# A change to a kernel

A Trainium2 kernel in Tile. Each change is traced through the code before it is run; then its result is given, and at the end why.

## The inputs

From the reference program:

~~~python
D_MODEL = 1024
BATCH = 1
SEQ = 512
DEPTH = 2
CTX_LEN = 256
GRID_W = 64
A_WIDTH = 512
A_GROUPS = 4
CHUNK = 128
B_HEADS = 8
B_QK_DIM = 64
B_V_DIM = 2 * B_QK_DIM
B_WIDTH = B_HEADS * B_V_DIM
QK_COLS = 2 * B_HEADS * B_QK_DIM
Q_BLOCK = 128
ROPE_THETA = 10000.0
C_WIDTH = 512
CONV_W = 3
N_BRANCH = 3
D_FF = 2816
EPS = 1e-6
A_U = 0
A_V = A_U + A_WIDTH
B_Q = A_V + A_WIDTH
B_K = B_Q + QK_COLS
B_V = B_K + QK_COLS
C_IN = B_V + B_WIDTH
GATE = C_IN + 3 * C_WIDTH
IN_COLS = GATE + N_BRANCH * D_MODEL
kernel_name = 'hybrid_sgu_diffattn_shortconv_dit'
_drawn_inputs = setup_inputs
def setup_inputs(seed: int = 0) -> dict:
    key = jax.random.key(seed)
    ks = jax.random.split(key, 32)
    D = D_MODEL
    def nrm(k, shape, scale):
        return jax.random.normal(k, shape, jnp.float32) * scale
    return {
        'x': nrm(ks[0], (BATCH, SEQ, D), 1.0),
        'c': nrm(ks[1], (BATCH, D), 1.0),
        'ctx': nrm(ks[2], (BATCH, CTX_LEN, D), 1.0),
        'c_ctx': nrm(ks[3], (D,), 1.0),
        'ada_w': nrm(ks[4], (DEPTH, D, 6 * D), 0.5 * D ** -0.5),
        'ada_b': nrm(ks[5], (DEPTH, 6 * D), 0.02),
        'norm1_g': 1.0 + nrm(ks[6], (DEPTH, D), 0.02),
        'norm2_g': 1.0 + nrm(ks[7], (DEPTH, D), 0.02),
        'w_in': nrm(ks[8], (DEPTH, D, IN_COLS), D ** -0.5),
        'sgu_ln_g': 1.0 + nrm(ks[9], (DEPTH, A_WIDTH), 0.02),
        'sgu_w': nrm(ks[10], (DEPTH, A_GROUPS, CHUNK, CHUNK), CHUNK ** -0.5),
        'sgu_b': 1.0 + nrm(ks[11], (DEPTH, A_GROUPS, CHUNK), 0.02),
        'q_norm_g': 1.0 + nrm(ks[12], (DEPTH, B_QK_DIM), 0.02),
        'k_norm_g': 1.0 + nrm(ks[13], (DEPTH, B_QK_DIM), 0.02),
        'lam_q1': nrm(ks[14], (DEPTH, B_QK_DIM), 0.1),
        'lam_k1': nrm(ks[15], (DEPTH, B_QK_DIM), 0.1),
        'lam_q2': nrm(ks[16], (DEPTH, B_QK_DIM), 0.1),
        'lam_k2': nrm(ks[17], (DEPTH, B_QK_DIM), 0.1),
        'subln_g': 1.0 + nrm(ks[18], (DEPTH, B_V_DIM), 0.02),
        'conv_w': nrm(ks[19], (DEPTH, CONV_W, C_WIDTH), CONV_W ** -0.5),
        'w_br_a': nrm(ks[20], (DEPTH, A_WIDTH, D), A_WIDTH ** -0.5),
        'w_br_b': nrm(ks[21], (DEPTH, B_WIDTH, D), B_WIDTH ** -0.5),
        'w_br_c': nrm(ks[22], (DEPTH, C_WIDTH, D), C_WIDTH ** -0.5),
        'w_out': nrm(ks[23], (DEPTH, D, D), D ** -0.5),
        'ffn_up': nrm(ks[24], (DEPTH, D, 2 * D_FF), D ** -0.5),
        'ffn_conv_w': nrm(ks[25], (DEPTH, CONV_W, 2 * D_FF), CONV_W ** -0.5),
        'ffn_conv_b': nrm(ks[26], (DEPTH, 2 * D_FF), 0.02),
        'ffn_down': nrm(ks[27], (DEPTH, D_FF, D), D_FF ** -0.5),
    }
def setup_inputs(seed=0):
    import zlib
    import numpy as np
    out = dict(_drawn_inputs(seed))
    spreads = {}
    factors = {'norm1_g': 4.613,
     'norm2_g': 17.838,
     'sgu_ln_g': 50.845,
     'sgu_b': 50.054,
     'q_norm_g': 32.15,
     'k_norm_g': 27.687,
     'lam_q1': 3.558,
     'lam_k1': 11.266,
     'lam_q2': 3.613,
     'lam_k2': 4.852,
     'subln_g': 200.0,
     'ffn_conv_b': 21.031}
    for name, (base, spread) in spreads.items():
        noise = np.random.default_rng([zlib.crc32(name.encode()), seed]).standard_normal(out[name].shape)
        drawn = base * np.exp(spread * noise) if base else spread * noise
        out[name] = __import__('jax').numpy.asarray(drawn.astype(out[name].dtype))
    for name, factor in factors.items():
        out[name] = (out[name] * factor).astype(out[name].dtype)
    return out
~~~

## The kernel

This version passes the check below. Parts that the changes do not touch are left out, as marked.

~~~python
import math
from contextlib import ExitStack
from itertools import islice
import numpy as np
import concourse.bass as bass
import concourse.tile as tile
from concourse import mybir
from concourse.masks import make_identity
F32 = mybir.dt.float32
F32R = mybir.dt.float32r
I32 = mybir.dt.int32
AF = mybir.ActivationFunctionType
ALU = mybir.AluOpType
AX = mybir.AxisListType
PSUM = bass.MemoryType.PSUM
DRAM = bass.MemoryType.DRAM
NL, NC, T, D = 512, 256, 768, 1024
# ... lines 18 to 30 left out
def weave(*gens):
    act = [[g, 0.0, float(tot)] for g, tot in gens]
    while act:
        act.sort(key=lambda e: e[1] / e[2])
        e = act[0]
        try:
            e[1] += next(e[0])
        except StopIteration:
            act.remove(e)
class Stream:
    def __init__(self, nc, dram, pool, rbufs, sbufs):
# ... lines 42 to 44 left out
        self.keys, self.loaded, self.split = [], 0, 0
# ... lines 46 to 50 left out
            t = self.pool.tile([128, 1024], F32, tag="wraw", bufs=self.rbufs, name="wraw")
# ... lines 52 to 54 left out
    def split_to(self, n):
        n = min(n, N_HALF)
        while self.split < n:
            i = self.split
# ... lines 59 to 62 left out
            self.nc.scalar.copy(hi, raw)
            self.lo_eng.tensor_tensor(lo, raw, hi.bitcast(F32), ALU.subtract)
            self.hl[i] = (hi, lo)
            self.split += 1
# ... lines 67 to 78 left out
        self.nc, self.dram, self.pool, self.bufs, self.limit = nc, dram, pool, bufs, 0
# ... lines 80 to 89 left out
        self.pool, self.bufs = pool, bufs
# ... lines 91 to 97 left out
class Net:
# ... lines 99 to 102 left out
    def rsqrt(self, pool, v, n, tag):
        y = pool.tile([128, n], F32, tag=tag + "y", bufs=1, name="rsy")
        t = pool.tile([128, n], F32, tag=tag + "t", bufs=1, name="rst")
        nv = pool.tile([128, n], F32, tag=tag + "n", bufs=1, name="rsn")
        self.rsqrt_in(y, v, t, nv)
        return y
    def rsqrt_in(self, y, v, t, nv):
        nc = self.nc
        nc.vector.tensor_scalar(y.bitcast(I32), v.bitcast(I32), 1, None, ALU.logical_shift_right)
        nc.vector.tensor_scalar(y.bitcast(I32), y.bitcast(I32), -1, 0x5F3759DF, ALU.mult, ALU.add)
        nc.vector.tensor_scalar(nv, v, -0.5, None, ALU.mult)
        for _ in range(3):
            nc.vector.tensor_tensor(t, y, y, ALU.mult)
            nc.vector.tensor_tensor(t, t, nv, ALU.mult)
            nc.vector.scalar_tensor_tensor(y, t, 1.5, y, ALU.add, ALU.mult)
    def split(self, hi, lo, x):
        self.nc.scalar.copy(hi, x)
        self.nc.vector.tensor_tensor(lo, x, hi.bitcast(F32), ALU.subtract)
    def gemm(self, w, ks, xs, segs, pss, c0=0, first=True, last=True):
# ... lines 122 to 124 left out
        for i, k in enumerate(ks):
# ... lines 126 to 129 left out
            for (o, m, _), ps in zip(segs, pss):
                nc.tensor.matmul(ps[:, :m], lhsT=hh, rhs=xh[:, o:o + m], start=st, stop=False)
                nc.tensor.matmul(ps[:, :m], lhsT=hh, rhs=xl[:, o:o + m], start=False, stop=False)
            for (o, m, _), ps in zip(segs, pss):
                nc.tensor.matmul(ps[:, :m], lhsT=hl, rhs=xh[:, o:o + m], start=False, stop=sp)
    def fm(self, key, ks=None, xs=None, segs=None, w=None, c0=0, ahead=True):
        segs = segs or self.segs
        w = w or self.ws.take(*key)
        pss = [self.mm.tile([128, 512], F32, tag="mm", name="mm") for _ in segs]
# ... lines 139 to 147 left out
    def ada_fin(self, cols, l, n):
        for s, c in enumerate(cols):
            self.nc.vector.tensor_tensor(self.mod[l][s][:, 4 * n:4 * n + 4], c,
                                         self.pc[l][:, PC_ADAB + 4 * n:PC_ADAB + 4 * n + 4], ALU.add)
    def ada_pe(self, l, n):
        nc = self.nc
        ps = self.ad.tile([128, 512], F32, tag="ad", name="ad")
# ... lines 155 to 164 left out
        nc.scalar.copy(rows, ps[0:2, :])
        yield 1000
        def fin():
            pt = self.ad.tile([128, 512], F32, tag="ad", name="ad")
            for i in range(4):
                nc.tensor.transpose(pt[:, 2 * i:2 * i + 2], rows[:, i * 128:(i + 1) * 128], self.ident[0:2, 0:2])
            pv = pt[:, 0:8].rearrange("p (i s) -> p s i", s=2)
            self.ada_fin([pv[:, s, :] for s in range(2)], l, n)
        yield fin
    def ada_dve(self, l, n):
# ... lines 175 to 177 left out
        for q in range(8):
# ... lines 179 to 181 left out
            for s in range(ns):
                sc = self.silu[:, q, s:s + 1]
                if q == 0:
                    nc.vector.tensor_scalar(acc[s], raw, sc, None, ALU.mult)
                else:
                    nc.vector.scalar_tensor_tensor(acc[s], raw, sc, acc[s], ALU.mult, ALU.add)
# ... lines 188 to 190 left out
        def fin():
            pt = self.ad.tile([128, 512], F32, tag="ad", name="ad")
            for s in range(ns):
                for i in range(4):
                    nc.tensor.matmul(pt[:, 4 * s + i:4 * s + i + 1], lhsT=acc[s][:, i * 128:(i + 1) * 128],
                                     rhs=self.ones[:, 0:1], start=True, stop=True)
            self.ada_fin([pt[:, 4 * s:4 * s + 4] for s in range(ns)], l, n)
        yield fin
    def ada_chunks(self, f, lst):
        pend = None
        for l, n in lst:
            for i, r in enumerate(f(l, n)):
                if pend and i == 1:
                    pend()
                    pend = None
                if callable(r):
                    pend = r
                else:
                    yield r
        if pend:
            pend()
        yield 500
# ... lines 213 to 217 left out
    def scales_set(self, sc, l, which, c0=0, c1=8):
        g = (PC_N1, PC_N2)[which]
        for s, (a, _) in enumerate(sc):
            self.nc.vector.scalar_tensor_tensor(a[:, c0:c1], self.mod[l][s][:, 24 * which + 8 + c0:24 * which + 8 + c1],
                                                1.0, self.pc[l][:, g + c0:g + c1], ALU.add, ALU.mult)
    def sq_acc(self, pool, k, x, o, m):
# ... lines 224 to 228 left out
        else:
            s = pool.tile([128, T], F32, tag="nsq", bufs=2, name="nsq")
            nc.scalar.activation(s[:, o:o + m], x, AF.Square)
            nc.vector.tensor_tensor(self.acc[:, o:o + m], self.acc[:, o:o + m], s[:, o:o + m], ALU.add)
    def norm_stat(self, o, m):
        nc = self.nc
        nb = m // 128
        ps = self.ad.tile([128, 512], F32, tag="ad", name="st")
        for b in range(nb):
            nc.tensor.matmul(ps[:, b:b + 1], lhsT=self.acc[:, o + b * 128:o + (b + 1) * 128],
                             rhs=self.ones[:, 0:1], start=True, stop=True)
        v = self.small.tile([128, nb], F32, tag=f"nv{nb}", bufs=2, name="nv")
        nc.vector.tensor_scalar(v, ps[:, 0:nb], 1.0 / D, EPS, ALU.mult, ALU.add)
        return self.rsqrt(self.small, v, nb, f"n{nb}")
    def norm_rows(self, dst, r, m):
        nc = self.nc
        ps = self.ad.tile([128, 512], F32, tag="ad", name="st")
        for b in range(m // 128):
            nc.tensor.matmul(ps[:, b * 128:(b + 1) * 128], lhsT=r[:, b:b + 1].to_broadcast([128, 128]),
                             rhs=self.ident, start=True, stop=True)
        nc.scalar.copy(dst, ps[:, :m])
    def norm_h(self):
        self.h = []
        for k in range(8):
            hh = self.slots.tile([128, T], F32R, tag=f"H{2 * k}", name="hh")
            hl = self.slots.tile([128, T], F32R, tag=f"H{2 * k + 1}", name="hl")
            self.h.append((hh, hl))
    def norm_apply(self, tmp, sc, xs, rb, seg, cut=8):
        nc = self.nc
        o, m, s = seg
        a, b = sc[s]
        def scaled(k):
            t = tmp()[:, :m]
            nc.vector.scalar_tensor_tensor(t, xs[k], a[:, k:k + 1], rb, ALU.mult, ALU.mult)
            return t
        t = None
        for k in range(8):
# ... lines 266 to 269 left out
            nc.vector.scalar_tensor_tensor(hl, t, b[:, k:k + 1], hh.bitcast(F32), ALU.add, ALU.subtract)
            t = t1
            yield
    def halves(self, pkeys, segs, evac):
        ws, pss = [], []
        def step(k, part, which=None):
            o = part[0]
            for i, key in enumerate(pkeys):
# ... lines 278 to 283 left out
                if len(pss[i]) == j:
                    pss[i].append(self.mm.tile([128, 512], F32, tag="mm", name="mm"))
# ... lines 286 to 297 left out
    def startup(self, xp, xt, load_x, pkeys, evac):
# ... lines 299 to 304 left out
        ada = self.ada_chunks(self.ada_pe, [(0, 0), (0, 2)])
        for k in range(8):
            next(ada)
            if len(xt) < 8:
                load_x()
            next(ada)
            for o, m, _ in (pa, pb):
# ... lines 312 to 316 left out
        for _ in ada:
            pass
        self.ws.split_to(2)
        sc = self.scales(0, 0)
        self.scales_set(sc, 0, 0, 0, 4)
# ... lines 322 to 328 left out
        ga, gb = (self.norm_apply(tmp, sc, [x[:, o:o + m] for x in xt], rb[:, o:o + m], (o, m, s), 4)
                  for o, m, s in (pa, pb))
        g1 = self.ada_chunks(self.ada_dve, [(0, 1)])
        g3 = self.ada_chunks(self.ada_pe, [(0, 3)])
        next(ga)
        for k in range(4):
            for _ in range(2):
                next(g1)
                next(g3)
            if k < 3:
                next(ga)
# ... lines 340 to 342 left out
        next(g3)
        for k in range(4):
            next(gb)
        for q in (g1, g3):
            for _ in q:
                pass
        self.scales_set(sc, 0, 0, 4, 8)
        next(ga)
        for k in range(4):
            step(k, pb)
        for k in range(4, 8):
            step(k, pa)
            next(ga if k < 7 else gb)
        for k in range(4, 8):
            if k > 4:
                next(gb)
# ... lines 359 to 364 left out
    def boundary(self, pool, l, which, xt, pkeys, segs, evac, tail, xb=None, tmpb=None):
        parts = self.parts()
        (ao, am, _), (bo, bm, _) = parts
        sc = self.scales(l, which)
        self.scales_set(sc, l, which)
# ... lines 370 to 379 left out
        for i, w in enumerate(ws):
            ps = self.mm.tile([128, 512], F32, tag="mm", name="mm")
            self.gemm(w, ks, xs, [parts[0]], [ps])
            resid(m0 + i, parts[0], ps)
        for i, w in enumerate(ws):
            ps = self.mm.tile([128, 512], F32, tag="mm", name="mm")
# ... lines 386 to 395 left out
        ga = self.norm_apply(tmp, sc, xa, rb[:, ao:ao + am], parts[0])
        next(ga)
        for k in range(8):
# ... lines 399 to 402 left out
            if k < 7:
                next(ga)
# ... lines 405 to 411 left out
        gb = self.norm_apply(tmp if both else tmpb, sc, [x[:, bo:bo + bm] for x in xt] if both else xb, rbb, parts[1])
        if both:
            for k in range(8):
                next(gb)
# ... lines 416 to 420 left out
    def attn_load(self, l):
        nc = self.nc
        rl = self.slots.tile([128, T], F32, tag="A7", name="rl")
        nc.gpsimd.dma_start(rl[:, 0:RW_N], self.d["rows"][l:l + 1, :].to_broadcast([128, RW_N]))
        cs = self.slots.tile([128, T], F32, tag="B0", name="cs")[:, 0:512].rearrange("p (i b c) -> p i b c", i=2, b=4)
        nc.gpsimd.dma_start(cs, self.d["rope"])
        return rl, cs
    def attn_setup(self, l, pool, rl, cs):
        nc = self.nc
        row = rl[:, 0:RW_N]
# ... lines 431 to 433 left out
        nc.vector.tensor_scalar(row[:, RW_QG:RW_QG + 64], row[:, RW_QG:RW_QG + 64], -0.125, None, ALU.mult)
        nc.vector.tensor_scalar(row[:, RW_QS:RW_QS + 64], row[:, RW_QS:RW_QS + 64], -0.125, None, ALU.mult)
        nc.vector.tensor_copy(self.gqk, row[:, 0:128].rearrange("p (q c) -> p q c", q=2))
        for i, (tab, r0) in enumerate(((self.cosg, RW_QG), (self.sing, RW_QS))):
            for q in range(2):
                for a in range(2):
                    nc.vector.tensor_tensor(
                        tab[:, q].rearrange("p (b a) c -> p b a c", a=2)[:, :, a, :], cs[:, i],
                        row[:, r0 + 64 * q:r0 + 64 * q + 64].unsqueeze(1).to_broadcast([128, 4, 64]), ALU.mult)
        lt = rl[:, 512:640].rearrange("p (i c) -> p i c", i=2)
        lam = row[:, RW_LAM:RW_LAM + 256].rearrange("p (i s c) -> p i s c", i=2, s=2)
        nc.vector.tensor_tensor(lt, lam[:, :, 0, :], lam[:, :, 1, :], ALU.mult)
        ls = pool.tile([128, 2], F32, tag="ls", name="ls")
        nc.vector.tensor_reduce(ls, lt, AX.X, ALU.add)
# ... lines 448 to 450 left out
        nc.vector.tensor_scalar(self.neglam, ls[:, 1:2], ls[:, 0:1], -lam_init, ALU.subtract, ALU.add)
    def qk_proj(self, l, h, pool, st):
# ... lines 453 to 455 left out
        zs = pool.tile([128, 2, 6, 128], F32, tag="zs", bufs=1, name="zs")
        ss = pool.tile([128, 3, 8], F32, tag="ss", bufs=1, name="ss")
        def stats(c):
            q0 = 0 if l == 0 or c < 2 else 1
            sq = pool.tile([128, 2, 256], F32, tag="rt", bufs=2, name="sq")
            nc.scalar.activation(sq[:, q0:], zs[:, q0:, 2 * c:2 * c + 2, :].rearrange("p q b c -> p q (b c)"), AF.Square)
            nc.vector.tensor_reduce(ss[:, c, 4 * q0:], sq[:, q0:].rearrange("p q (s c) -> p (q s) c", c=64), AX.X, ALU.add)
        for b in range(6 if l == 0 else 4):
            ps = self.mm.tile([128, 512], F32, tag="mm", name="mm")
# ... lines 465 to 474 left out
            if b == 5:
                self.ws.ahead()
            nc.scalar.copy(zs[:, :, b, :], ps[:, :256].rearrange("p (q c) -> p q c", q=2))
            if b % 2:
                stats(b // 2)
            yield 1300
        if l == 1:
            ps = self.mm.tile([128, 512], F32, tag="mm", name="mm")
            for k in range(8):
                hi, lo = (wa, wb)[k // 4]
                c = (k % 4) * 256 + 128
                hh, hl = self.h[k]
                nc.tensor.matmul(ps[:, :256], lhsT=hi[:, c:c + 128], rhs=hh[:, 512:768], start=(k == 0), stop=False)
                nc.tensor.matmul(ps[:, :256], lhsT=hi[:, c:c + 128], rhs=hl[:, 512:768], start=False, stop=False)
                nc.tensor.matmul(ps[:, :256], lhsT=lo[:, c:c + 128], rhs=hh[:, 512:768], start=False, stop=(k == 7))
                if k == 3:
                    yield 1300
# ... lines 492 to 504 stand in the diff
        ssf = st["ss"].rearrange("p c s -> p (c s)")
        if l == 1:
            nc.vector.memset(ssf[:, 16:20], 1.0)
        nc.vector.tensor_scalar(ssf, ssf, 1.0 / QD, EPS, ALU.mult, ALU.add)
        st["r"] = self.rsqrt(pool, ssf, 24, "qk")
    def qk_rope(self, l, c, pool, st):
        nc = self.nc
        q0 = 0 if l == 0 or c < 2 else 1
        nq = 2 - q0
        zn = st["zs"][:, q0:, 2 * c:2 * c + 2, :].rearrange("p q b (a e) -> p q (b a) e", a=2)
        rr = st["r"][:, 8 * c + 4 * q0:8 * c + 8].rearrange("p (q s) -> p q s", q=nq)
        nc.vector.tensor_tensor(zn, zn, rr.unsqueeze(3).to_broadcast([128, nq, 4, 64]), ALU.mult)
        yt = pool.tile([128, 2, 4, 64], F32, tag="ry", bufs=2, name="ry")
        y = yt[:, q0:]
        if c < 2:
            t2 = pool.tile([128, 2, 4, 64], F32, tag="rt", bufs=2, name="rt")
            cg, sg = self.cosg[:, :, 4 * c:4 * c + 4, :], self.sing[:, :, 4 * c:4 * c + 4, :]
            nc.vector.tensor_tensor(t2[:, :, :, 0:32], zn[:, :, :, 32:64], sg[:, :, :, 0:32], ALU.mult)
            nc.vector.tensor_tensor(t2[:, :, :, 32:64], zn[:, :, :, 0:32], sg[:, :, :, 32:64], ALU.mult)
            nc.vector.tensor_tensor(y, zn, cg, ALU.mult)
            nc.vector.tensor_tensor(y, y, t2, ALU.add)
        else:
            nc.vector.tensor_tensor(y, zn, self.gqk[:, q0:].unsqueeze(2).to_broadcast([128, nq, 4, 64]), ALU.mult)
        return yt, q0
    def qk_hl(self, yt, q0, pool):
        nc = self.nc
        qs = None
        if q0 == 0:
            qs = pool.tile([128, 4, 192], F32R, tag="qs", bufs=2, name="qs")
            nc.scalar.copy(qs.rearrange("p s (v e) -> p s v e", v=3)[:, :, 0::2, :],
                           yt[:, 0].unsqueeze(2).to_broadcast([128, 4, 2, 64]))
            nc.vector.tensor_tensor(qs[:, :, 64:128], yt[:, 0], qs[:, :, 0:64].bitcast(F32), ALU.subtract)
        ks = pool.tile([128, 4, 128], F32R, tag="ks", bufs=2, name="ks")
        nc.scalar.copy(ks[:, :, 0:64], yt[:, 1])
        nc.vector.tensor_tensor(ks[:, :, 64:128], yt[:, 1], ks[:, :, 0:64].bitcast(F32), ALU.subtract)
        return qs, ks
    def qk_tr(self, l, h, pool, st):
        nc = self.nc
        qT = pool.tile([128, 2, 2, T], F32R, tag="qT", bufs=1, name="qT")
        kT = [self.slots.tile([128, T], F32R, tag=f"B{1 + a}", name="kT") for a in range(2)]
        yield 500
        for c in range(3):
            qs, ks = st.pop(("rope", c))
            t0 = c * 256
            for v in range(3):
                if v < 2 and c == 2 and l == 1:
                    continue
                pt = self.mm.tile([128, 512], F32R, tag="mm", name="mmT")
                for a in range(2):
                    for b in range(2):
                        src = qs[:, 2 * b + a, 64 * v:64 * v + 128] if v < 2 else ks[:, 2 * b + a, :]
                        nc.tensor.transpose(pt[:, (2 * a + b) * 128:(2 * a + b + 1) * 128], src, self.identr)
                pf = pt.bitcast(F32)
                if v < 2:
                    nc.scalar.copy(qT[:, v, :, t0:t0 + 256], pf.rearrange("p (a t) -> p a t", a=2))
                else:
                    for a in range(2):
                        nc.scalar.copy(kT[a][:, t0:t0 + 256], pf[:, 256 * a:256 * a + 256])
# ... lines 563 to 568 left out
    def v_proj(self, l, h, pool, st):
        nc = self.nc
        w = self.ws.take("v", l, h)
        zv = self.slots.tile([128, T], F32, tag="B0", name="zv")
        for o, m, _ in ((0, 512, 0), (512, 256, 1)):
            ps = self.mm.tile([128, 512], F32, tag="mm", name="mm")
# ... lines 575 to 580 left out
            nc.scalar.copy(zv[:, o:o + m], ps[:, :m])
            yield 2.6 * m
        st["zv"] = zv
    def v_tr(self, l, h, pool, st):
# ... lines 585 to 589 left out
        for b0, nb in ((0, 4), (4, 2)):
            pt = self.mm.tile([128, 512], F32, tag="mm", name="mmT")
            for b in range(nb):
                nc.tensor.transpose(pt[:, b * 128:(b + 1) * 128], zv[:, (b0 + b) * 128:(b0 + b + 1) * 128], self.ident)
            pv = pt[:, :nb * 128].rearrange("p (b e) -> p b e", b=nb)
            nc.scalar.copy(vh[:, b0:b0 + nb, :], pv)
            nc.vector.tensor_tensor(vl[:, b0:b0 + nb, :], pv, vh[:, b0:b0 + nb, :].bitcast(F32), ALU.subtract)
            yield 430
    def c_first(self, key, pss, segs):
        _, l, b, i = key
        nc = self.nc
        if b == 1:
            self.cp[i] = self.slots.tile([128, T], F32, tag=("A4", "A5")[i], name="cp")
        for (o, m, _), ps in zip(segs, pss):
            p = self.cp[i][:, o:o + m]
            if b == 1:
                nc.scalar.copy(p, ps[:, :m])
            else:
                nc.vector.tensor_tensor(p, p, ps[:, :m], ALU.mult)
    def c_fill(self, l, pool, scr):
        nc = self.nc
        segs = self.segs
        n = sum(s[1] for s in segs)
        pc = self.pc[l]
        def half(b, i, evac, kind="c", mid=None):
            w = self.ws.take(kind, l, b, i) if kind == "c" else self.ws.take(kind, l, i)
            for o, m, _ in segs:
                ps = self.mm.tile([128, 512], F32, tag="mm", name="mm")
# ... lines 618 to 626 left out
        def mul(dst):
            def f(o, m, ps):
                nc.vector.tensor_tensor(dst[:, o:o + m], dst[:, o:o + m], ps[:, :m], ALU.mult)
            return f
        ps = self.cp
        def first(i):
            ps[i] = self.slots.tile([128, T], F32, tag="B7", name="cp")
            return half(1, i, lambda o, m, q: nc.scalar.copy(ps[i][:, o:o + m], q[:, :m]))
# ... lines 635 to 645 left out
        for i in range(N_VS):
            v = self.slots.tile([128, T], F32, tag=("B0", "B7")[i], name="vg")
            self.vg.append(v)
            yield half(0, i, lambda o, m, q: nc.scalar.copy(v[:, o:o + m], q[:, :m]), "vs")
    def scores(self, pool, st, t0, k0, nk):
# ... lines 651 to 666 left out
        for a in range(2):
            if nk > 256:
                nc.vector.tensor_reduce(mn[:, a:a + 1], ss[a], AX.X, ALU.min)
            if self.np % 3 < 2:
                pa = self.slots.tile([128, T], F32, tag=f"B{3 + 2 * (self.np % 3) + a}", name="pa")
# ... lines 672 to 678 left out
    def combine(self, p, sm, nk):
# ... lines 680 to 683 left out
        nc.vector.tensor_scalar(p[0][:, :nk], p[0][:, :nk], rc[:, 0:1], None, ALU.mult)
        nc.vector.tensor_tensor(c1, rc[:, 1:2], self.neglam, ALU.mult)
        nc.vector.scalar_tensor_tensor(p[1][:, :nk], p[1][:, :nk], c1, p[0][:, :nk], ALU.mult, ALU.add)
        return p[1]
    def to_at(self, st, a, nk, j, pool):
# ... lines 689 to 692 left out
        for b0 in range(0, nk // 128, 4):
            nb = min(4, nk // 128 - b0)
            pt = self.mm.tile([128, 512], F32, tag="mm", name="mmT")
            for b in range(nb):
                nc.tensor.transpose(pt[:, b * 128:(b + 1) * 128], a[:, (b0 + b) * 128:(b0 + b + 1) * 128], self.ident)
            pv = pt[:, :nb * 128].rearrange("p (b e) -> p b e", b=nb)
            dh = st["ah"][:, b0:b0 + nb, j * 128:j * 128 + 128]
            dl = st["al"][:, b0:b0 + nb, j * 128:j * 128 + 128]
            nc.scalar.copy(dh, pv)
            nc.vector.tensor_tensor(dl, pv, dh.bitcast(F32), ALU.subtract)
    def av(self, st, kt0, nkt, yb, t0):
        nc = self.nc
        po = self.mm.tile([128, 512], F32, tag="mm", name="mmT")
# ... lines 706 to 710 left out
        nc.scalar.copy(yb[:, t0:t0 + 256], po[:, :256])
    def attn(self, l, h, pool, st):
        yb = self.slots.tile([128, T], F32, tag=f"A{h}", name="yb")
# ... lines 714 to 718 left out
        sc, am = {}, {}
        for i in range(n + 4):
# ... lines 721 to 727 left out
            if i < n:
                sc[i] = self.scores(pool, st, *seq[i])
            if 0 <= i - 1 < n:
                am[i - 1] = self.combine(*sc.pop(i - 1))
            yield 1300
    def subln(self, l, pool):
        nc = self.nc
        segs = self.segs
        nb = sum(s[1] for s in segs) // 128
        n = nb * 128
        sq = {}
        zsel = pool.tile([128, T], F32R, tag="yk", name="zsel")
        nc.vector.memset(zsel.bitcast(F32)[:, 0:256], 0.0)
        nc.vector.memset(zsel.bitcast(F32)[:, 127:128], 1.0)
        def square(h):
            q = self.slots.tile([128, T], F32, tag=("B6", "B1")[h % 2], name="ssq")
            nc.scalar.activation(q[:, :n], self.yb[h][:, :n], AF.Square)
            hi = pool.tile([128, T], F32R, tag="yk", name="sqh")
            lo = pool.tile([128, T], F32R, tag="yk", name="sql")
            self.split(hi[:, :n], lo[:, :n], q[:, :n])
            sq[h] = hi, lo
        for h in range(3):
            square(h)
        yield 3700
        pss = [self.ad.tile([128, 512], F32, tag="ad", name="ssum") for _ in segs]
        for h in range(8):
            if h < 5:
                square(h + 3)
            for i, w in enumerate(sq.pop(h)):
                for (o, m, _), ps in zip(segs, pss):
                    nc.tensor.matmul(ps[:, :m], lhsT=zsel[:, 127 - h:255 - h], rhs=w[:, o:o + m],
                                     start=(h == 0 and i == 0), stop=(h == 7 and i == 1))
            yield 700
        v = pool.tile([128, T], F32, tag="yk", name="srs")
        for (o, m, _), ps in zip(segs, pss):
            nc.vector.tensor_scalar(v[0:8, o:o + m], ps[0:8, :m], 1.0 / VD, EPS, ALU.mult, ALU.add)
        yield 1500
        pt = self.ad.tile([128, 512], F32, tag="ad", name="ssum")
# ... lines 766 to 793 stand in the diff
            s = src[:, o:o + m] if srcs is None else srcs[i][:, :m]
            if bias is None:
                nc.scalar.activation(dst[:, o:o + m], s, AF.Identity, scale=w[1])
            else:
                nc.scalar.activation(dst[:, o:o + m], s, AF.Identity, scale=w[1], bias=bias)
            nc.vector.scalar_tensor_tensor(dst[:, o + 1:o + m], s[:, :m - 1], w[0], dst[:, o + 1:o + m],
                                           ALU.mult, ALU.add)
            nc.vector.scalar_tensor_tensor(dst[:, o:o + m - 1], s[:, 1:], w[2], dst[:, o:o + m - 1],
                                           ALU.mult, ALU.add)
    def load_c(self, l, pool, scr):
# ... lines 804 to 813 stand in the diff
            yh = pool.tile([128, T], F32R, tag="yk", name="yh")
# ... lines 815 to 820 stand in the diff
        segs = self.segs
        n = sum(s[1] for s in segs)
        nb = n // 128
        pc = self.pc[l]
        wst = pool.tile([128, 4, 128], F32, tag="wst", name="wst")
        nc.gpsimd.dma_start(wst, self.d["wst"][l])
        bb = pool.tile([128, 4, 128], F32, tag="bb", name="bb")
        nc.gpsimd.dma_start(bb, self.d["sgub"][l:l + 1].to_broadcast([128, 4, 128]))
        vg = self.vg
        for v in vg:
            nc.scalar.activation(v[:, :n], v[:, :n], AF.Gelu_apprx_tanh)
        for i in range(N_VS, 4):
            pv = self.fm(("vs", l, i))
            v = self.slots.tile([128, T], F32, tag=f"B{i}", name="vg")
            for (o, m, _), ps in zip(segs, pv):
                nc.scalar.activation(v[:, o:o + m], ps[:, :m], AF.Gelu_apprx_tanh)
            vg.append(v)
# ... lines 838 to 842 left out
        def ugate(g):
            pu = self.fm(("u", l, g))
            u = self.slots.tile([128, T], F32, tag=("B4", "B5")[g % 2], name="ug")
            for (o, m, _), ps in zip(segs, pu):
                nc.scalar.activation(u[:, o:o + m], ps[:, :m], AF.Gelu_apprx_tanh)
            us[g] = u
        ugate(0)
        yield 7800
        for b in range(nb):
            pt = self.mm.tile([128, 512], F32, tag="mm", name="mm")
            for i in range(4):
                nc.tensor.transpose(pt[:, i * 128:(i + 1) * 128], vg[i][:, b * 128:(b + 1) * 128], self.ident)
            nc.scalar.copy(vt[:, b, :], pt)
            st6 = pool.tile([128, 6], F32, tag="st6", bufs=2, name="st6")
            nc.vector.bn_stats(st6, vt[:, b, :])
            nc.vector.bn_aggr(mv[:, b, :], st6)
        ve = pool.tile([128, nb], F32, tag="ve", name="ve")
        nc.vector.tensor_scalar(ve, mv[:, 0:nb, 1], EPS, None, ALU.add)
        r = self.rsqrt(pool, ve, nb, "ln")
        for b in range(nb):
            nc.vector.tensor_scalar(vt[:, b, :], vt[:, b, :], mv[:, b, 0:1], r[:, b:b + 1], ALU.subtract, ALU.mult)
# ... lines 864 to 870 stand in the diff
                for b in range(m // 128):
                    nc.tensor.matmul(ps[:, b * 128:(b + 1) * 128], lhsT=vt[:, o // 128 + b, g * 128:(g + 1) * 128],
                                     rhs=wst[:, g, :], start=True, stop=True)
                nc.vector.scalar_tensor_tensor(
# ... lines 875 to 881 stand in the diff
            self.ya.append((yh, yl))
            if g == 0:
                lc = self.load_c(l, pool, self.cscr)
                next(lc)
            if g + 2 < 4:
                ugate(g + 2)
                yield 7800
        for _ in lc:
            pass
        yield 1300
    def gate(self, l, b, j, pool):
        nc = self.nc
        pg = self.fm(("g", l, b, j))
        s = pool.tile([128, T], F32, tag="t1", bufs=2, name="sg")
        for (o, m, _), ps in zip(self.segs, pg):
            nc.scalar.activation(s[:, o:o + m], ps[:, :m], AF.Sigmoid)
        return s
    def merge_ac(self, l, pool):
        nc = self.nc
        segs = self.segs
        n = sum(s[1] for s in segs)
        self.mp = []
# ... lines 904 to 917 stand in the diff
            self.mp.append(mp)
            yield 7800
    def merge_b(self, l, pool):
        nc = self.nc
        segs = self.segs
        n = sum(s[1] for s in segs)
        ybs = []
        for h in range(8):
            yh = pool.tile([128, T], F32R, tag="yk", name="ybh")
            yl = pool.tile([128, T], F32R, tag="yk", name="ybl")
            self.split(yh[:, :n], yl[:, :n], self.yb[h][:, :n])
            ybs.append((yh, yl))
        self.m = []
        for j in range(8):
            sb = self.gate(l, 1, j, pool)
            yield 7800
            pb = self.fm(("wb", l, j), xs=ybs)
            for (o, m, _), ps in zip(segs, pb):
                nc.vector.tensor_tensor(sb[:, o:o + m], sb[:, o:o + m], ps[:, :m], ALU.mult)
            nc.gpsimd.tensor_tensor(sb[:, :n], sb[:, :n], self.mp[j][:, :n], ALU.add)
            mh = self.slots.tile([128, T], F32R, tag=f"A{j}", name="mh")
            ml = self.slots.tile([128, T], F32R, tag=f"B{j}", name="ml")
            self.split(mh[:, :n], ml[:, :n], sb[:, :n])
            self.m.append((mh, ml))
            yield 7800
    def residual(self, dst, x, ps, g, j, seg):
        _, m, s = seg
        self.nc.vector.scalar_tensor_tensor(dst, ps[:, :m], self.mod[self.l][s][:, g + j:g + j + 1], x,
                                            ALU.mult, ALU.add)
# ... lines 947 to 963 left out
    def ffn(self, l, pool, resid):
        nc = self.nc
        segs = self.segs
        n = sum(s[1] for s in segs)
        pc = self.pc[l]
        for gi, (j0, j1) in enumerate(GROUPS):
            act = []
            for j in range(j0, j1):
# ... lines 972 to 981 left out
                def glu(cs=cs, i=j - j0):
                    nc.gpsimd.tensor_tensor(cs[1][:, :n], cs[1][:, :n], cs[0][:, :n], ALU.mult)
                    ah = self.slots.tile([128, T], F32R, tag=f"A{i}", name="ah")
                    al = self.slots.tile([128, T], F32R, tag=f"B{i}", name="al")
                    self.split(ah[:, :n], al[:, :n], cs[1][:, :n])
# ... lines 987 to 999 left out
    def run(self):
        tc, nc, d = self.tc, self.nc, self.d
        S_FULL, S_LAT = ((0, 512, 0), (512, 256, 1)), ((0, 512, 0),)
        def psum_all():
            es = ExitStack()
            self.ad = es.enter_context(tc.tile_pool(name="ad", bufs=2, space=PSUM))
            self.mm = es.enter_context(tc.tile_pool(name="mm", bufs=6, space=PSUM))
            return es
        def run(g):
            for _ in g:
                pass
        with tc.tile_pool(name="const", bufs=1) as const, tc.tile_pool(name="w", bufs=1) as wp, \
                tc.tile_pool(name="slots", bufs=1) as slots, tc.tile_pool(name="scr", bufs=1, space=DRAM) as scr:
            self.slots, self.small = slots, const
            cc = const.tile([128, 8, 2], F32, name="cc")
            nc.scalar.dma_start(cc, d["cc"])
            self.silu = const.tile([128, 8, 2], F32, name="silu")
            nc.scalar.activation(self.silu, cc, AF.Silu)
            self.ws = Stream(nc, d["w"], wp, 2, 3)
            self.ast = Raw(nc, d["ada"], None, 0)
            self.ident = const.tile([128, 128], F32, name="ident")
# ... lines 1021 to 1026 stand in the diff
            for l in range(2):
                t = const.tile([128, PC_N], F32, name=f"pc{l}")
                nc.scalar.dma_start(t, d["pcol"][l])
                self.pc.append(t)
                self.mod.append([const.tile([128, 48], F32, name=f"mod{l}{s}") for s in range(2)])
            xscr = scr.tile([8, 128, NL], F32, name="xscr")
            cscr = self.cscr = scr.tile([4, 128, T], F32, name="cscr")
            self.yb = [None] * 8
            xpool = tc.tile_pool(name="x0", bufs=1)
            xp = xpool.__enter__()
            xt = []
            mmp = psum_all()
            def load_x():
                t = xp.tile([128, T], F32, tag=f"x{len(xt)}", name="x")
                nc.sync.dma_start(t, d["xT"][len(xt)])
                xt.append(t)
            self.segs = S_FULL
# ... lines 1044 to 1046 left out
            ada_m = {0: [(0, n) for n in range(4, 12)], 1: [(1, n) for n in range(4, 12)]}
            ada_f = {0: [(1, n) for n in range(4)], 1: []}
            for l in range(2):
# ... lines 1050 to 1056 left out
                self.segs, self.l = segs, l
                cgen = self.c_fill(l, lambda: ap, cscr)
                mmp.close()
                xpool.__exit__(None, None, None)
                with tc.tile_pool(name="attn", bufs=1) as ap, tc.tile_pool(name="pmm", bufs=4, space=PSUM) as self.mm, \
                        tc.tile_pool(name="ps", bufs=2, space=PSUM) as self.sp:
                    self.ws.lo_eng = nc.gpsimd
                    st = [dict() for _ in range(8)]
                    def fill(count):
                        while count:
                            g = next(cgen, None)
                            if g is None:
                                return
                            yield from g
                            count -= 1
                    chalf = 7800 if l == 0 else 5200
                    def project(h):
# ... lines 1074 to 1079 stand in the diff
                        y = self.qk_rope(l, 0, ap, st[h])
                        yield next(vp)
                        st[h]["rope", 0] = self.qk_hl(*y, ap)
                        yield from vp
                        y = self.qk_rope(l, 1, ap, st[h])
                        yield from fill(1)
                        st[h]["rope", 1] = self.qk_hl(*y, ap)
                        yield from self.qk_tr(l, h, ap, st[h])
                    cost = 23500 + chalf + 6800
                    p0 = project(0)
                    if gb:
                        for _ in range(8):
                            next(gb)
                            next(p0)
                    self.attn_setup(l, ap, *tabs)
                    run(p0)
                    run(self.v_tr(l, 0, ap, st[0]))
                    for h in range(8):
                        a = self.attn(l, h, ap, st[h]), 20200 if l == 0 else 15200
                        if h < 7:
                            weave(a, (project(h + 1), cost))
                            run(self.v_tr(l, h + 1, ap, st[h + 1]))
                        else:
                            weave(a, (fill(99), (1 + N_VS) * chalf))
                self.ws.lo_eng = nc.vector
                mmp = psum_all()
                lam_init = 0.8 - 0.6 * math.exp(-0.3 * l)
                self.subg = const.tile([128, 1], F32, tag="subg", bufs=1, name="subg")
                nc.vector.tensor_scalar(self.subg, self.pc[l][:, PC_SUB:PC_SUB + 1], 1.0 - lam_init, None, ALU.mult)
                with tc.tile_pool(name="yk", bufs=16) as yk:
                    class PP:
                        def __init__(self, tmp):
                            self.tmp = tmp
                        def tile(self, shape, dt, tag=None, bufs=None, name=None):
                            if tag == "yk":
                                return yk.tile(shape, dt, tag=tag, name=name)
                            return self.tmp.tile(shape, dt, tag=tag, bufs=bufs or 1, name=name)
                    with tc.tile_pool(name="tmpa", bufs=1) as tmp:
                        pp = PP(tmp)
                        weave((self.branch_a(l, pp), 62000 - 7800 * N_VS), (self.subln(l, pp), 20000))
                    with tc.tile_pool(name="tmpb", bufs=1) as tmp:
                        pp = PP(tmp)
                        def merge():
# ... lines 1123 to 1129 stand in the diff
                n = sum(s[1] for s in self.segs)
                for k in range(8):
                    t = xp.tile([128, T], F32, tag=f"x{k}", name="x")
                    nc.gpsimd.dma_start(t[:, :n], d["xT"][k] if l == 0 else xscr[k])
                    xt.append(t)
                tail = self.w_out(l, xp, xt)
                with tc.tile_pool(name="ff", bufs=1) as fp:
                    def evac(key, pss):
                        self.pre[key[2:]] = self.up(fp, l, *key[2:], pss)
                    self.boundary(xp, l, 1, xt, [("up", l, 0, 0), ("up", l, 1, 0), ("up", l, 0, 1)], self.segs, evac, tail)
                    xb = []
                    def resid(mt, s, ps, last, l=l):
                        o, m, _ = s
                        x = y = xt[mt][:, o:o + m]
                        if last and l == 0 and o:
                            if not xb:
                                for tag in ("A6", "B6", "B7"):
                                    t = slots.tile([128, T], F32, tag=tag, name="xb")
# ... lines 1148 to 1157 left out
                    weave((self.ffn(l, fp, resid), 530000),
                          (self.ada_chunks(self.ada_dve, ada_f[l]), 10000 * len(ada_f[l]) + 1000))
# ... lines 1160 to 1263 left out
~~~

## The check

Each version is built for the chip and then run in the instruction-level simulator with its race detector on. The run must end, and the outputs must be finite and agree with the reference within bounds. A version can fail by a data race, a semaphore race, a deadlock, NaN or inf, wrong values, a read of memory that it has not written, or a refusal by the build. The simulator fills memory that was never written with NaN and refuses most reads of bytes that still belong to an earlier tile. Tile gives a tile its slot at its first write; tiles of one tag take their slots in the order in which the code first writes them, while other ready work may be reordered; a deadlock over slots is found when the kernel is built. The race detector takes semaphore waits and drains, with what follows from them, as order. Queue order serves between TensorE's matmuls and transposes, except in the row-tile case below; on another engine it does not order a compute instruction's write after an earlier compute instruction's read, whatever the distance. It also counts as data races, when nothing orders them, two engines on one PSUM bank and 32-partition quadrant, reads included; two matmuls from different row tiles of one tiling mode into one bank and quadrant; and two Pool instructions in which different Q7 cores both read or both write the same 16 partitions, the cores being counted from each operand's start partition. A wait on an engine's compute instruction covers its earlier compute instructions. Most reads of SBUF or PSUM bytes last written under another tensor's name are refused, padding included.

## Change 1, to the kernel above

~~~diff
--- before.py
+++ after.py
@@ -492,13 +492,14 @@
             self.ws.ahead()
             kc = pool.tile([128, 2, 4, 64], F32, tag="ry", bufs=2, name="kc").rearrange("p q s c -> p (q s c)")[:, :256]
             nc.scalar.copy(kc, ps[:, :256])
+            def kc_tr():
+                pt = self.mm.tile([128, 512], F32, tag="mm", name="mmT")
+                for b in range(2):
+                    nc.tensor.transpose(pt[:, b * 128:(b + 1) * 128], kc[:, b * 128:(b + 1) * 128], self.ident)
+                nc.scalar.copy(zs[:, 1, 4:6, :], pt[:, :256].rearrange("p (b c) -> p b c", b=2))
+                stats(2)
+            st["kc"] = kc_tr
             yield 1300
-            pt = self.mm.tile([128, 512], F32, tag="mm", name="mmT")
-            for b in range(2):
-                nc.tensor.transpose(pt[:, b * 128:(b + 1) * 128], kc[:, b * 128:(b + 1) * 128], self.ident)
-            nc.scalar.copy(zs[:, 1, 4:6, :], pt[:, :256].rearrange("p (b c) -> p b c", b=2))
-            stats(2)
-            yield 300
         st["zs"], st["ss"] = zs, ss
     def qk_norm(self, l, h, pool, st):
         nc = self.nc
@@ -766,28 +767,32 @@
         for b in range(nb):
             nc.tensor.transpose(pt[:, b * 8:b * 8 + 8], v[0:8, b * 128:(b + 1) * 128], self.ident[0:8, 0:8])
         v2 = pool.tile([128, T], F32, tag="yk", name="srs")
-        vv, y, t, nv = (v2[:, 64 * i:64 * i + 8 * nb] for i in range(4))
+        vv, w, t, nv = (v2[:, 64 * i:64 * i + 8 * nb] for i in range(4))
+        y = v2[:, 256:256 + 40 * nb].rearrange("p (b c) -> p b c", c=40)
+        nc.vector.memset(y, 0.0)
         nc.vector.tensor_copy(vv, pt[:, 0:8 * nb])
-        self.rsqrt_in(y, vv, t, nv)
+        self.rsqrt_in(w, vv, t, nv)
+        for c in (0, 32):
+            nc.vector.tensor_copy(y[:, :, c:c + 8], w.rearrange("p (b c) -> p b c", c=8))
         yield 3500
-        rh = pool.tile([128, T], F32R, tag="yk", name="rh")
-        rl = pool.tile([128, T], F32R, tag="yk", name="rl")
+        rr = self.slots.tile([128, T], F32R, tag="B7", name="rr")
         for o, m, _ in segs:
             pt = self.ad.tile([128, 512], F32, tag="ad", name="ssum")
             for b in range(m // 128):
-                c = o // 16 + 8 * b
-                nc.tensor.transpose(pt[0:8, b * 128:(b + 1) * 128], y[:, c:c + 8], self.ident)
-            self.split(rh[0:8, o:o + m], rl[0:8, o:o + m], pt[0:8, :m])
-        yield 2500
+                nc.tensor.transpose(pt[0:40, b * 128:(b + 1) * 128], y[:, o // 128 + b, :], self.ident)
+            nc.scalar.copy(rr[0:40, o:o + m], pt[0:40, :m])
+            nc.vector.tensor_tensor(rr[32:40, o:o + m], pt[32:40, :m], rr[32:40, o:o + m].bitcast(F32), ALU.subtract)
+        self.rr = rr
+    def subln_apply(self):
+        nc = self.nc
         for h in range(8):
-            sel = self.identr[0:8, h:h + 1].to_broadcast([8, 128])
-            for o, m, _ in segs:
+            sel = self.sel2[0:40, h:h + 1].to_broadcast([40, 128])
+            for o, m, _ in self.segs:
                 ps = self.mm.tile([128, 512], F32, tag="mm", name="mm")
-                nc.tensor.matmul(ps[:, :m], lhsT=sel, rhs=rh[0:8, o:o + m], start=True, stop=False)
-                nc.tensor.matmul(ps[:, :m], lhsT=sel, rhs=rl[0:8, o:o + m], start=False, stop=True)
+                nc.tensor.matmul(ps[:, :m], lhsT=sel, rhs=self.rr[0:40, o:o + m], start=True, stop=True)
                 nc.vector.scalar_tensor_tensor(self.yb[h][:, o:o + m], self.yb[h][:, o:o + m], self.subg,
                                                ps[:, :m], ALU.mult, ALU.mult)
-            yield 700
+            yield 15000
     def conv(self, dst, src, w, bias, segs, srcs=None):
         nc = self.nc
         for i, (o, m, _) in enumerate(segs):
@@ -804,10 +809,12 @@
         n = sum(s[1] for s in self.segs)
         self.yc = []
         cl = []
-        for i in range(4):
-            c = self.slots.tile([128, T], F32, tag=f"B{i}", name="cl")
+        def load(i):
+            c = self.slots.tile([128, T], F32, tag=("B0", "B2", "B3", "B0")[i], name="cl")
             self.nc.gpsimd.dma_start(c[:, :n], scr[i][:, :n])
             cl.append(c)
+        for i in range(3):
+            load(i)
         yield 1000
         for i in range(4):
             c = cl[i]
@@ -815,6 +822,8 @@
             yl = pool.tile([128, T], F32R, tag="yk", name="yl")
             self.split(yh[:, :n], yl[:, :n], c[:, :n])
             self.yc.append((yh, yl))
+            if i == 0:
+                load(3)
             yield 1000
     def branch_a(self, l, pool):
         nc = self.nc
@@ -864,7 +873,7 @@
         ugate(1)
         yield 7800
         for g in range(4):
-            mx = self.slots.tile([128, T], F32, tag=("B6", "B7")[g % 2], name="mx")
+            mx = self.slots.tile([128, T], F32, tag=("B6", "B1")[g % 2], name="mx")
             lng = pc[:, PC_LNG + g:PC_LNG + g + 1]
             for o, m, _ in segs:
                 ps = self.mm.tile([128, 512], F32, tag="mm", name="mm")
@@ -875,7 +884,7 @@
                     mx[:, o:o + m].rearrange("p (b c) -> p b c", c=128), ps[:, :m].rearrange("p (b c) -> p b c", c=128),
                     lng, bb[:, g, :].unsqueeze(1).to_broadcast([128, m // 128, 128]), ALU.mult, ALU.add)
             u = us.pop(g)
-            nc.gpsimd.tensor_tensor(mx[:, :n], mx[:, :n], u[:, :n], ALU.mult)
+            (nc.gpsimd if g < 2 else nc.vector).tensor_tensor(mx[:, :n], mx[:, :n], u[:, :n], ALU.mult)
             yh = pool.tile([128, T], F32R, tag="yk", name="yh")
             yl = pool.tile([128, T], F32R, tag="yk", name="yl")
             self.split(yh[:, :n], yl[:, :n], mx[:, :n])
@@ -904,14 +913,14 @@
         for j in range(8):
             sa = self.gate(l, 0, j, pool)
             yield 7800
+            sc = self.gate(l, 2, j, pool)
+            yield 7800
             w = self.ws.take("wac", l, j)
             pa = self.fm(None, ks=[0, 1, 2, 3], xs=self.ya, w=w, c0=0)
             mp = self.slots.tile([128, T], F32, tag=f"B{j}", name="mp")
             for (o, m, _), ps in zip(segs, pa):
                 nc.vector.tensor_tensor(mp[:, o:o + m], sa[:, o:o + m], ps[:, :m], ALU.mult)
             pcx = self.fm(None, ks=[0, 1, 2, 3], xs=self.yc, w=w, c0=4)
-            yield 7800
-            sc = self.gate(l, 2, j, pool)
             for (o, m, _), ps in zip(segs, pcx):
                 nc.vector.tensor_tensor(sc[:, o:o + m], sc[:, o:o + m], ps[:, :m], ALU.mult)
             nc.gpsimd.tensor_tensor(mp[:, :n], mp[:, :n], sc[:, :n], ALU.add)
@@ -1021,6 +1030,8 @@
             make_identity(nc, self.ident)
             self.identr = const.tile([128, 128], F32R, name="identr")
             nc.scalar.copy(self.identr, self.ident)
+            self.sel2 = const.tile([40, 8], F32R, name="sel2")
+            nc.vector.tensor_tensor(self.sel2, self.ident[0:40, 0:8], self.ident[0:40, 32:40], ALU.add)
             self.ones = const.tile([128, 128], F32, name="ones")
             nc.vector.memset(self.ones, 1.0)
             self.pc, self.mod = [], []
@@ -1074,6 +1085,9 @@
                         yield from self.qk_proj(l, h, ap, st[h])
                         vp = self.v_proj(l, h, ap, st[h])
                         yield next(vp)
+                        if l:
+                            st[h]["kc"]()
+                            yield next(vp)
                         self.qk_norm(l, h, ap, st[h])
                         yield next(vp)
                         yield next(vp)
@@ -1123,7 +1137,7 @@
                             yield from self.merge_ac(l, pp)
                             yield from self.merge_b(l, pp)
                         self.ast.start(tmp, len(ada_m[l]), 2, nc.gpsimd)
-                        weave((merge(), 312000), (self.ada_chunks(self.ada_dve, ada_m[l]), 9000 * len(ada_m[l]) + 1000))
+                        weave((merge(), 312000), (self.subln_apply(), 312000), (self.ada_chunks(self.ada_dve, ada_m[l]), 9000 * len(ada_m[l]) + 1000))
                 xpool = tc.tile_pool(name=f"x{l + 1}", bufs=1)
                 xp = xpool.__enter__()
                 xt = []
~~~

### Trace

1. Hunks in order:
 - `qk_proj`: the l == 1 key transposes move into closure `kc_tr` (tags `ry`, `mm`, `rt`).
 - `subln`: `y` becomes 40 columns per block. One F32R tile `rr` (slot B7) replaces `rh`/`rl`.
 - `subln_apply`: new generator with K=40 matmuls.
 - `load_c`: tags become B0, B2, B3, B0.
 - `branch_a`: `mx` uses B6/B1, and for g ≥ 2 the gating product moves to VectorE.
 - `merge_ac`: both gates come before `wac`.
 - `run`: adds `sel2`, the `kc` call with one more `next(vp)`, and a third weave member.

2. Does `kc_tr` still precede its consumers? `project` runs `qk_proj`, one `next(vp)`, `st[h]["kc"]()`, another `next(vp)`, then `qk_norm`. The closure writes `zs[:, 1, 4:6, :]`, and `stats(2)` with q0 = 1 writes `ss[:, 2, 4:]`. `qk_norm` then memsets flat 16:20 and reads all 24. Every column has a writer, so the order holds. `kc` is one of two `ry` tiles. The next `ry` tile comes in `qk_rope`, after the closure, so both slots suffice.

3. Does the fifth bare `next(vp)` at l == 1 exhaust the generator? The old code took four and then `yield from vp`. `v_proj` has one printed yield per segment, `2.6 * m`; the rest are in left-out lines. A segment is 24 matmuls of m columns, about 10·m ns, and four yields of 2.6·m make 10.4·m. That suggests eight yields over two segments. This is consistent with five, though not printed.

4. `p0` is advanced eight times alongside `gb` before `attn_setup`. Nothing before the `kc` copy changed. The edit removes a yield after it, and `zv` (B0, shared with `cs`) comes later still. The printed b loop alone gives four yields, and the l == 1 block gives one at k == 3 and one after the copy. Left-out lines 465 to 474 may add more. The removed `yield 300` stands where the `vp` step after `qk_proj` now comes, so at a fixed count of eight `zv` could be reached only one step earlier. The block's own yields and those of four b passes at two each already make ten before that point, more than the eight, which fits the k == 3 halving printed below them.

5. PSUM in attention: the `kc_tr` tile opens while the first `v_proj` tile still accumulates. Its slot frees after the ScalarE copy, which depends only on those two transposes. Two open `mm` tiles out of four, plus short-lived attention tiles, form no cycle.

6. `subln` indices with nb = 6: vv 0:48, w 64:112, t 128:176, nv 192:240, y 256:496 of 768, all disjoint. `memset(y)` fills all 40 columns per block, then columns 0:8 and 32:40 receive w. Transposing [128, 40] gives pt[0:40], with rows 8 to 31 zero. ScalarE writes rr[0:40] rounded. VectorE then sets rr[32:40] = pt[32:40] − rr[32:40], both starting at partition 32, with one PSUM input. Rows 0:8 hold hi and rows 32:40 hold lo. VectorE reads the bank after the ScalarE write of rr, a tracked dependence, so the two engines do not meet in it.

7. `sel2` row p, column c is 1 where p = c or p = 32 + c, from `ident[0:40, 0:8] + ident[0:40, 32:40]`. A K=40 product gives hi[h] + lo[h] on all 128 outputs, with one `start=True, stop=True`. Both operands start at partition 0, are F32R and are fully written. For l = 1, rr is written and read over 0:512 only. The value equals the old two-matmul sum.

8. Can B7 deadlock? `("B0", "B7")[i]` puts vg[1] in B7, read by the block transposes after `ugate(0)`'s yield. With N_VS = 2, and one yield per remaining vs tile assumed in the left-out lines, the branch total is 46400 and the transposes resume at 23400, ratio 0.504. `subln` totals run 3700, then 9300, 10800, 14300 of 20000. At 9300 (0.465) it steps to 10800 (0.54), then the branch emits its transposes. The rr part runs from 14300, ratio 0.715. With N_VS = 1 the transposes come at 31200/54200 = 0.576, still earlier. Fewer hidden yields only move them earlier.

9. When does rr end? `mp` at j = 7 also takes B7. `subln_apply` issues h = 7 at 105000/312000 = 0.337. mp[7] is first written after 7·23400 + 15600 = 179400, ratio 0.575. `merge_b` reads `self.yb` after 187200, ratio 0.6. All in-place scalings of yb are traced before the splits, so the dependences point the right way.

10. B1 for `mx`: odd `ssq` tiles finish with h = 7, squared at subln cost 6500. If N_VS = 1, vg[1] is read before the g loop. mx g = 1 then g = 3 are each split before reuse. `load_c` no longer touches B1. B0, B2 and B3 hold vg tiles already transposed when `next(lc)` runs. `load(3)` waits for the split of cl[0] and is appended before i = 3. The last three splits need nothing from it.

11. `yk` has 16 slots. ya and yc fill all 16, so v2 must be free. Its last readers, the rr transposes, are emitted at 0.715, before the final yc tiles. Removing rh and rl lowers demand. The tile rr is in `slots`, so it survives the closing of `tmpa`.

12. `merge_ac`: tag `t1` has two slots, for sa and sc. The next sa waits only for the mp product. `wac` is used for pa and pcx straight after its take, and at most two tiles per `fm` open in six banks. The take order changes from g0, wac, g2 to g0, g2, wac. `Stream` begins with `self.keys` as `[]`, which fits recording at each take. The deciding lines are left out.

13. The VectorE product for g ≥ 2 has two SBUF inputs starting at partition 0, is in place, and follows the mx write on the same engine with a tracked wait. The closest look went to rr in B7, closed by the ratios 0.504 < 0.715 and 0.337 < 0.575. Residual doubt sits in the hidden stream order and the `v_proj` yield count. The forecast is a pass.

Verdict before the run: it passes the check (chance of passing: 83 in 100).

### Result

The version passed the check.

## Why change 1 passed

A near version deadlocked:

~~~text
DeadlockException: Deadlock detected!
Tile wraw_6781 (needed by I-6782, InstDMACopy from kernel.py::52) is waiting for a slot of tag 'wraw' (without tag= or offset=, a tile's tag is its name) of pool 'w' (bufs=2); all of that tag's slots are held by wraw_6586, wraw_6693.
Tile mx_6711 (needed by I-6717, InstTensorScalarPtr from kernel.py::879) is waiting for a slot of tag 'B1' of pool 'slots' (bufs=1); all of that tag's slots are held by cl_6633.
[cut]
~~~

From that version to this one:

~~~diff
--- before.py
+++ after.py
@@ -810,8 +810,10 @@
         self.yc = []
         cl = []
-        for i in range(4):
-            c = self.slots.tile([128, T], F32, tag=f"B{i}", name="cl")
+        def load(i):
+            c = self.slots.tile([128, T], F32, tag=("B0", "B2", "B3", "B0")[i], name="cl")
             self.nc.gpsimd.dma_start(c[:, :n], scr[i][:, :n])
             cl.append(c)
+        for i in range(3):
+            load(i)
         yield 1000
         for i in range(4):
@@ -821,4 +823,6 @@
             self.split(yh[:, :n], yl[:, :n], c[:, :n])
             self.yc.append((yh, yl))
+            if i == 0:
+                load(3)
             yield 1000
     def branch_a(self, l, pool):
~~~

The easiest break was slot B1. Inside `branch_a`, `next(lc)` runs at g = 0 and loads the `cl` tiles; `mx` for g = 1 is written later, in B1 under `("B6", "B1")[g % 2]`.

The near version loaded `cl[1]` into B1 through `tag=f"B{i}"`. That slot frees only after `self.split(yh[:, :n], yl[:, :n], c[:, :n])` reads the tile. This split writes `yk` tiles that come after those of g = 1 in code order, and those need `mx`. So `mx` waits for `cl[1]`, whose split waits behind `mx`. The message shows the first half: `mx_6711` waits for B1, held by `cl_6633`. The `wraw_6781` wait is likely downstream; the text is cut before its chain.

`("B0", "B2", "B3", "B0")[i]` keeps B1 out of `load_c`. Three loads precede the loop's remaining passes, and `load(3)` follows the split of `cl[0]`, so B0's second load needs only a read already written before it. In the kernel before the change, `mx` used B6 and B7, so no `mx` tile waited for `cl[1]` in B1.

The rule is the stated check's: one tag's tiles are first written in code order. The build finds such a cycle, so nothing of the near version reaches a chip.

The trace in hindsight. The forecast was right. Step 10 decided it with "`load_c` no longer touches B1", but did not show the cycle that the old tag would close; step 13 ranked `rr` in B7 as riskiest instead.

Step 10 is false in "The last three splits need nothing from it": the split at i = 3 reads `cl[3]`, which `load(3)` fills, so only those at i = 1 and i = 2 need nothing.

Steps 3, 4, 8 and 12 rested on left-out lines: the `v_proj` yields, the `qk_proj` yields, the hidden vs yields and `Stream`. The pass settles that none of them breaks the build or the simulator run; their counts stay unprinted.

To carry over. When a change moves a single-buffered tile to another tag, list every tile of that tag in first-write order, and check that the earlier holder's last reader does not itself wait, through another tag's order, for the new tile.
